# A change to a kernel

A Trainium2 kernel in raw Bass. Each change is traced through the code before it is run; then its result is given, and at the end why.

## The inputs

From the reference program:

~~~python
D_MODEL = 1024
BATCH = 1
SEQ = 256
DEPTH = 2
RET_HEADS = 4
RET_DK = 128
RET_DV = 128
RET_CHUNK = 128
ROPE_BASE = 10000.0
RET_QK_W = RET_HEADS * RET_DK
RET_V_W = RET_HEADS * RET_DV
POOL_WINDOWS = (2, 4, 8, 16)
POOL_GROUPS = 4
POOL_GROUP_DIM = 128
POOL_W = POOL_GROUPS * POOL_GROUP_DIM
SSM_HEADS = 16
SSM_HEAD_DIM = 64
SSM_INNER = SSM_HEADS * SSM_HEAD_DIM
SSM_GROUPS = 2
SSM_STATE = 128
SSM_CONV = 4
SSM_CHUNK = 128
SSM_XBC = SSM_INNER + 2 * SSM_GROUPS * SSM_STATE
FOX_HEADS = 4
FOX_HEAD_DIM = 128
FOX_BLOCK = 128
FOX_W = FOX_HEADS * FOX_HEAD_DIM
N_BRANCH = 4
D_FF = 2816
N_SUBLAYERS = 3
RMS_EPS = 1e-6
GN_EPS = 1e-5
IN_SIZES = (RET_QK_W, RET_QK_W, RET_V_W, RET_V_W, POOL_W, SSM_INNER, SSM_XBC, SSM_HEADS, FOX_W, FOX_W, FOX_W, FOX_HEADS, N_BRANCH * D_MODEL)
IN_WIDTH = 2 * RET_QK_W + 2 * RET_V_W + POOL_W + SSM_INNER + SSM_XBC + SSM_HEADS + 3 * FOX_W + FOX_HEADS + N_BRANCH * D_MODEL
F32 = jnp.float32
_drawn_inputs = setup_inputs
def setup_inputs(seed: int = 0) -> dict:
    key = jax.random.key(seed)
    ks = jax.random.split(key, 24)
    nrm = jax.random.normal
    L, D = DEPTH, D_MODEL
    dt0 = jnp.exp(jax.random.uniform(ks[15], (L, SSM_HEADS), minval=np.log(1e-3), maxval=np.log(1e-1)))
    return {
        "x": nrm(ks[0], (BATCH, SEQ, D), F32),
        "c": nrm(ks[1], (BATCH, D), F32),
        "w_ada": nrm(ks[2], (L, D, 3 * N_SUBLAYERS * D), F32) * D ** -0.5,
        "b_ada": nrm(ks[3], (L, 3 * N_SUBLAYERS * D), F32) * 0.01,
        "norm_pre": 1.0 + 0.05 * nrm(ks[4], (L, N_SUBLAYERS, D), F32),
        "norm_post": 1.0 + 0.05 * nrm(ks[5], (L, N_SUBLAYERS, D), F32),
        "w_ffn_in": nrm(ks[6], (L, 2, D, 2 * D_FF), F32) * D ** -0.5,
        "w_ffn_out": nrm(ks[7], (L, 2, D_FF, D), F32) * D_FF ** -0.5,
        "w_in": nrm(ks[8], (L, D, IN_WIDTH), F32) * D ** -0.5,
        "b_forget": 2.0 + 0.5 * nrm(ks[9], (L, FOX_HEADS), F32),
        "pool_w": nrm(ks[10], (L, POOL_GROUPS, POOL_GROUP_DIM, POOL_GROUP_DIM), F32) * POOL_GROUP_DIM ** -0.5,
        "pool_scale": 1.0 + 0.1 * nrm(ks[11], (L, POOL_W), F32),
        "conv_w": nrm(ks[12], (L, SSM_CONV, SSM_XBC), F32) * SSM_CONV ** -0.5,
        "conv_b": nrm(ks[13], (L, SSM_XBC), F32) * 0.01,
        "dt_bias": dt0 + jnp.log(-jnp.expm1(-dt0)),
        "a_log": jnp.log(jax.random.uniform(ks[14], (L, SSM_HEADS), minval=1.0, maxval=16.0)),
        "d_skip": 1.0 + 0.1 * nrm(ks[16], (L, SSM_HEADS), F32),
        "ssm_norm": 1.0 + 0.05 * nrm(ks[17], (L, SSM_INNER), F32),
        "w_ret_out": nrm(ks[18], (L, RET_V_W, D), F32) * RET_V_W ** -0.5,
        "w_pool_out": nrm(ks[19], (L, POOL_W, D), F32) * POOL_W ** -0.5,
        "w_ssm_out": nrm(ks[20], (L, SSM_INNER, D), F32) * SSM_INNER ** -0.5,
        "w_fox_out": nrm(ks[21], (L, FOX_W, D), F32) * FOX_W ** -0.5,
        "w_out": nrm(ks[22], (L, D, D), F32) * D ** -0.5,
    }
def setup_inputs(seed=0):
    import zlib
    import numpy as np
    out = dict(_drawn_inputs(seed))
    spreads = {}
    factors = {'conv_b': 8.0, 'd_skip': 3.166, 'ssm_norm': 3.044, 'b_ada': 2.692, 'pool_scale': 2.704}
    for name, (base, spread) in spreads.items():
        noise = np.random.default_rng([zlib.crc32(name.encode()), seed]).standard_normal(out[name].shape)
        drawn = base * np.exp(spread * noise) if base else spread * noise
        out[name] = __import__('jax').numpy.asarray(drawn.astype(out[name].dtype))
    for name, factor in factors.items():
        out[name] = (out[name] * factor).astype(out[name].dtype)
    return out
~~~

## The kernel

This version passes the check below. Parts that the changes do not touch are left out, as marked.

~~~python
from contextlib import ExitStack
import numpy as np
import concourse.bass as bass
from concourse import mybir
F32 = mybir.dt.float32
F32R = mybir.dt.float32r
I32 = mybir.dt.int32
ACT = mybir.ActivationFunctionType
ALU = mybir.AluOpType
AX_X = mybir.AxisListType.X
P = 128
D = 1024
T = 256
TT = T // P
KD = D // P
DEPTH = 2
FF = 2816
KF = FF // P
HEADS = 4
SH = 16
SHD = 64
HALF = 512
RMS_EPS = 1e-6
GN_EPS = 1e-5
NEG = -1e30
SUBS = 3 * DEPTH
UNITS = KF // 2
N_IN = 4 * UNITS
N_FFN = N_IN + KF
TAIL = 6
N_RAW = 8
N_HI = 7
C_RQ, C_RK, C_RV, C_RG, C_PU, C_SZ, C_XBC, C_DT, C_FQ, C_FK, C_FV, C_FF, C_GL = (
    0, 512, 1024, 1536, 2048, 2560, 3584, 5120, 5136, 5648, 6160, 6672, 6676)
MIX = [("fv", C_FV, 4, True), ("dtff", 0, 1, True), ("pu", C_PU, 4, False)]
# ... lines 36 to 45 left out
MIX_AT = [sum(m[2] for m in MIX[:i]) for i in range(len(MIX))]
WOUT = MIX_AT[-1] + MIX[-1][2]
N_MIX = WOUT + KD
MIX_OF = [i for i, m in enumerate(MIX) for _ in range(m[2])]
def at_unit(name, n=0):
    return [MIX_AT[i] for i, m in enumerate(MIX) if m[0] == name][n]
def after_unit(name, n=0):
    return [MIX_AT[i] + m[2] for i, m in enumerate(MIX) if m[0] == name][n]
EARLY = 3
FIRST_ORDER = [(u, q) for u in range(EARLY) for q in (0, 2)] + [(u, q) for u in range(EARLY) for q in (1, 3)]
FIRST_ORDER += [(u, q) for u in range(EARLY, UNITS) for q in range(4)]
def unit_of(s, c):
    return FIRST_ORDER[c] if s == 0 else (c // 4, c % 4)
def units_at(s, c, part, later):
    return [unit_of(s, c - later)[0]] if 0 <= c - later < N_IN and unit_of(s, c - later)[1] == part else []
COUNT = [N_MIX if s % 3 == 1 else N_FFN for s in range(SUBS)]
BASE = [sum(COUNT[:s]) for s in range(SUBS + 1)]
CHUNKS = BASE[SUBS]
def landings(g):
    s = max(i for i in range(SUBS) if BASE[i] <= g)
    return 2 if s % 3 == 1 and g - BASE[s] == at_unit("dtff") else 1
LANDED = [16 * sum(landings(h) for h in range(g % N_RAW, g + 1, N_RAW)) for g in range(CHUNKS)]
def splits_on_pool(g):
    s = max(i for i in range(SUBS) if BASE[i] <= g)
    c = g - BASE[s]
    return s % 3 == 1 and c in (15, 17, 19, 21, 23)
LO_COUNT = []
for _g in range(CHUNKS):
    LO_COUNT.append(1 + sum(splits_on_pool(h) == splits_on_pool(_g) for h in range(_g)))
PARTS = (1, 0, 2)
ADA_FIRST = 16
def ada_places(s):
    places = {}
    if s == 0:
        for i in range(ADA_FIRST, 24):
            places.setdefault(8 + i - ADA_FIRST, []).append((0, i))
    if s + 1 < SUBS:
        for i in range(24):
            c = int(50 + 2.1 * i) if s % 3 == 1 else int(16 + 1.75 * i) if s == 0 else 10 + 2 * i
            places.setdefault(c, []).append((s + 1, i))
    return places
ADA_AT = {step: (s, c) for s in range(SUBS) for c, steps in ada_places(s).items() for step in steps}
A_SUM_FFN = 34
ADA_ASKED = {}
_steps = [(0, i) for i in range(ADA_FIRST, 24)] + [(t, i) for t in range(1, SUBS) for i in range(24)]
for _m, _step in enumerate(_steps):
    if _m < 2:
# ... lines 93 to 96 left out
def ada_slice(w_ada, t, i):
    n, k = PARTS[i // 8], i % 8
    col = (t % 3) * 3 * D + n * D
    return w_ada[t // 3, k * P:(k + 1) * P, col:col + D]
K_ID, K_NEGT, K_ZERO, K_NEGF, K_T0, K_T1, K_COS, K_SIN, K_FIX, K_DEC = (
    0, 128, 256, 384, 512, 640, 768, 1024, 1280, 1344)
K_N = K_DEC + HEADS * 384
V_SSMN, V_PSC, V_CB, V_CW, V_B20, V_ALOG, V_DSK = (0, 8, 12, 24, 72, 92, 108)
V_N = 116
# ... lines 106 to 113 left out
    t[:, K_T1:K_T1 + P] = np.where(j <= i, 1.0, 0.0)
    half = P // 2
    inv = 10000.0 ** (-np.arange(half, dtype=np.float64) / half)
    ang = np.arange(T)[None, :] * inv.astype(np.float32).astype(np.float64)[:, None]
    t[:, K_COS:K_COS + T] = np.concatenate([np.cos(ang), np.cos(ang)], 0)
    t[:, K_SIN:K_SIN + T] = np.concatenate([-np.sin(ang), np.sin(ang)], 0)
    for g in range(4):
        w = 2 ** (g + 1)
        t[:, K_FIX + 16 * g:K_FIX + 16 * g + 16] = w / np.minimum(np.arange(16) + 1, w)
    for h in range(HEADS):
        gamma = 1.0 - 2.0 ** (-5.0 - h)
        q = np.arange(T)[None, :]
        for off, jj, qq in ((0, j, q), (T, j + P, q[:, P:])):
            rel = (qq - jj).astype(np.float64)
            blk = np.where(rel >= 0, gamma ** np.maximum(rel, 0.0), 0.0) * P ** -0.5
            t[:, K_DEC + 384 * h + off:K_DEC + 384 * h + off + blk.shape[1]] = blk
    return t
class Signal:
    def __init__(self, sem, per):
        self.sem, self.per = sem, per
    def at(self, turn, n):
        return turn * self.per + n
class Order:
    def __init__(self, eng, sem):
        self.eng, self.sem, self.n = eng, sem, 0
    def mark(self, ins):
        self.n += 1
        ins.then_inc(self.sem, 1)
        return self.n
    def need(self, n):
        self.eng.wait_ge(self.sem, n)
    def __call__(self, ins):
        self.need(self.mark(ins))
FIRST_STEPS = [(1, 0, k) for k in range(2, 8)] + [(0, 1, k) for k in range(8)] + [(1, 1, k) for k in range(8)]
FIRST_SHIFT, FIRST_SCALE, LATE_SHIFT = 6, 14, 22
def vector_table(b_forget, pool_scale, conv_w, conv_b, dt_bias, a_log, d_skip, ssm_norm):
    t = np.zeros((P, DEPTH, V_N), np.float32)
    for l in range(DEPTH):
        t[:, l, V_SSMN:V_SSMN + 8] = ssm_norm[l].reshape(8, P).T
        t[:, l, V_PSC:V_PSC + 4] = pool_scale[l].reshape(4, P).T
        t[:, l, V_CB:V_CB + 12] = conv_b[l].reshape(12, P).T
        t[:, l, V_CW:V_CW + 48] = conv_w[l].reshape(48, P).T
        t[:, l, V_B20:V_B20 + 16] = dt_bias[l]
        t[:, l, V_B20 + 16:V_B20 + 20] = b_forget[l]
        t[:, l, V_ALOG:V_ALOG + 16] = a_log[l]
        t[0:64, l, V_DSK:V_DSK + 8] = d_skip[l, 0::2]
        t[64:128, l, V_DSK:V_DSK + 8] = d_skip[l, 1::2]
    return t
def build(nc, x_d, c_d, w_ada, b_ada, norm_pre, norm_post, w_ffn_in, w_ffn_out, w_in, pool_w, w_ret_out, w_pool_out,
          w_ssm_out, w_fox_out, w_out, vecs_d, consts_d, out_d):
    with ExitStack() as ctx:
        ctx.enter_context(nc.allow_non_contiguous_dma(reason="small per-layer vectors"))
        cursor = [(nc.sbuf_base + 63) // 64 * 64]
        def at(name, shape, dt, offset):
            return nc.alloc_sbuf_tensor_at(name, shape, dt, offset=offset)
        def nbytes(shape):
            n = 4
            for s in shape[1:]:
                n *= s
            return (n + 31) // 32 * 32
        def sb(name, shape, dt=F32):
            off = cursor[0]
            cursor[0] += nbytes(shape)
            assert cursor[0] <= nc.sbuf_usable_end, (name, cursor[0])
            return at(name, shape, dt, off), off
        def sem(name):
            return ctx.enter_context(nc.semaphore(name))
        X, _ = sb("x_res", [P, TT, D])
        Y, _ = sb("y_tok", [P, TT, D])
        HH, _ = sb("h_hi", [P, KD, T], F32R)
        HL, _ = sb("h_lo", [P, KD, T], F32R)
        RAW, raw_off = sb("w_raw", [P, N_RAW, D])
        WL = at("w_lo", [P, N_RAW, D], F32R, raw_off)
        WH, _ = sb("w_hi", [P, N_HI, D], F32R)
        KC, _ = sb("consts", [P, K_N])
        VECS, _ = sb("vectors", [P, DEPTH, V_N])
        ACC, _ = sb("ada_acc", [P, 3 * D])
        SLAB, _ = sb("ada_slab", [P, 2, D])
        AROW, _ = sb("scale_row", [P, D])
        GROW, _ = sb("gate_row", [P, D])
        CS, _ = sb("c_silu", [P, KD])
        ONE, _ = sb("one", [P, 2])
        SY, _ = sb("y_square_sums", [P, 2 * TT])
        SX, _ = sb("x_square_sums", [P, 2 * TT])
        NV, _ = sb("newton_v", [P, 8])
        NT, _ = sb("newton_t", [P, 8])
        NH, _ = sb("newton_nh", [P, TT])
        SV, _ = sb("square_part", [P, TT])
        RT, _ = sb("root", [P, TT])
        EPS, _ = sb("eps", [P, 1])
        DUMMY, _ = sb("dummy", [P, 1])
        DG, dg_off = sb("rstd_diagonal", [P, TT, P])
        ZF = at("dt_by_feature", [P, T], F32, dg_off)
        AR = at("decay_rows", [P, T], F32R, dg_off)
        SEL, _ = sb("row_selector", [P, 20], F32R)
        RB, _ = sb("rstd_tok", [P, TT])
        TB, _ = sb("newton_tb", [P, TT])
        RSTD, _ = sb("rstd", [P, 8])
        RSSM, _ = sb("rstd_ssm", [P, TT])
# ... lines 213 to 217 left out
        DTV, _ = sb("dt", [P, 2, 16])
        DA, _ = sb("da", [P, 2, 64])
        AEXP, _ = sb("a_exp", [P, 20])
        ACUM, _ = sb("a_cum", [P, 2, 20])
        VMEAN, _ = sb("ret_v_mean", [P, TT, HEADS])
        MX, _ = sb("fox_max", [P, 2, HEADS])
        SUM, _ = sb("fox_sum", [P, 2, HEADS])
        RIN, _ = sb("fox_rsum", [P, 2, HEADS])
        work = cursor[0]
        cursor_work = [work]
        def wk(name, shape, dt=F32):
            off = cursor_work[0]
            cursor_work[0] += nbytes(shape)
            assert cursor_work[0] <= nc.sbuf_usable_end, (name, cursor_work[0])
            return at(name, shape, dt, off), off
        AH, _ = wk("act_hi", [P, KF, T], F32R)
        AL, _ = wk("act_lo", [P, KF, T], F32R)
        GS, _ = wk("gate_silu", [P, 2, 2, T])
        A32, _ = wk("act_full", [P, 2, 2, T])
        cursor_work[0] = work
        PSLAB, _ = wk("ada_slab_first", [P, ADA_FIRST, D])
        cursor_work[0] = work
        SZ, _ = wk("z_silu", [P, 8, T])
        XBC, xbc_off = wk("xbc", [P, 12, T])
        XDT, xdt_off = wk("x_dt", [P, TT, D])
        YSH = at("y_ssm_hi", [P, 8, T], F32R, xbc_off)
        YSL = at("y_ssm_lo", [P, 8, T], F32R, xdt_off)
        FQ, fq_off = wk("fox_q", [P, HEADS, T])
        FK, fk_off = wk("fox_k", [P, HEADS, T])
        FV, _ = wk("fox_v", [P, TT, HEADS * P])
        YFH = at("y_fox_hi", [P, HEADS, T], F32R, fq_off)
        YFL = at("y_fox_lo", [P, HEADS, T], F32R, fk_off)
        PU, pu_off = wk("pool_u", [P, HEADS, T])
        PW, pw_off = wk("pool_w1", [P, HEADS, T])
        YPH = at("y_pool_hi", [P, HEADS, T], F32R, pu_off)
        YPL = at("y_pool_lo", [P, HEADS, T], F32R, pw_off)
        RV = at("ret_v", [P, TT, HEADS * P], F32, pu_off)
        RG = at("ret_g", [P, HEADS, T], F32, pw_off)
        RQ, rq_off = wk("ret_q", [P, HEADS, T])
        RK, rk_off = wk("ret_k", [P, HEADS, T])
        YRH = at("y_ret_hi", [P, HEADS, T], F32R, rq_off)
        YRL = at("y_ret_lo", [P, HEADS, T], F32R, rk_off)
        GATE, gate_off = wk("gate", [P, TT, HALF])
        SWAP = at("rotary_swap", [P, HEADS, T], F32, gate_off)
        SCR, scr_off = wk("scratch", [P, 2, HEADS, 384])
        SCF = [at(f"scratch_t{b}", [P, HEADS, T], F32, scr_off + b * HEADS * 384 * 4) for b in range(2)]
        SQS = at("squares_ssd", [P, 8, T], F32, xdt_off)
        CB = at("c_b_products", [P, 2, 384], F32, rk_off)
        PM = at("pool_m", [P, P * HEADS], F32, rq_off)
        PS = ctx.enter_context(nc.psum_tensor("ps", [P, 8, HALF], F32))
        def quad(b):
            return PS[:, b:b + 2, :].rearrange("p b (h i) -> p (b h) i", h=2)
        def con(a, n):
            return KC[:, a:a + n]
        def vec(l, a, n=1):
            return VECS[:, l, a:a + n]
        ident = con(K_ID, P)
        one = ONE[:, 0:1]
        ones = one.to_broadcast([P, P])
        def part(n):
            return ACC[:, n * D:(n + 1) * D]
        landed = [sem(f"chunk_landed{s}") for s in range(N_RAW)]
        w_hi = sem("w_hi_split")
        w_lo = sem("w_lo_split")
        w_lo_pool = sem("w_lo_split_on_pool")
        w_used = sem("w_chunk_used")
        ada_landed = [sem(f"ada_landed{s}") for s in range(2)]
        ada_first = [sem(f"ada_first_landed{s}") for s in range(ADA_FIRST)]
        first_used = sem("ada_first_used")
        first_a_ps = sem("first_half_scale_row_in_psum")
        first_a_ok = sem("first_half_scale_row_ready")
        first_pre = [sem(f"first_pre_row_landed{s}") for s in range(2)]
        late_x = sem("second_half_x_scaled")
        ada_used = Signal(sem("ada_used"), 24)
        acc_zero = Signal(sem("ada_acc_zeroed"), 3)
        bias_landed = [Signal(sem(f"ada_bias_landed{n}"), 16) for n in range(3)]
        pre_landed = Signal(sem("pre_row_landed"), 16)
        post_landed = Signal(sem("post_row_landed"), 16)
        a_ps = Signal(sem("scale_row_in_psum"), 1)
        a_ok = Signal(sem("scale_row_ready"), 1)
        g_ps = Signal(sem("gate_row_in_psum"), 1)
        g_ok = Signal(sem("gate_row_ready"), 1)
        y0_ps = Signal(sem("y_first_tokens_in_psum"), 1)
        ysq_ok = Signal(sem("y_squared"), 4)
        yg_ok = Signal(sem("y_gated"), 4)
        x_ok = Signal(sem("x_updated"), 4)
        xsq_ok = Signal(sem("x_squared"), 4)
        yrt_ok = Signal(sem("y_root_ready"), 2)
        xrt_ok = Signal(sem("x_root_ready"), 2)
        part_ok = Signal(sem("square_part_ready"), 4)
        f_ok = Signal(sem("x_scaled_ready"), 2)
        t_ps = Signal(sem("h_in_psum"), 4)
        hh_ok = Signal(sem("h_hi_ready"), 4)
        hl_ok = Signal(sem("h_lo_ready"), 4)
        gs_ok = Signal(sem("gate_silu_ready"), UNITS)
        a32_ok = Signal(sem("act_full_ready"), UNITS)
        ah_ok = Signal(sem("act_hi_ready"), UNITS)
        al_ok = Signal(sem("act_lo_ready"), UNITS)
        fv_ok = Signal(sem("fox_v_ready"), 1)
        fq_ok = Signal(sem("fox_q_ready"), 1)
        fk_ok = Signal(sem("fox_k_ready"), 1)
# ... lines 319 to 405 left out
        N_SMALL = 2
        block = ctx.enter_context(nc.Block())
        @block.sync
        def _(sp):
# ... lines 410 to 418 left out
                def load(dst, src):
                    sp.dma_start(dst, src).then_inc(landed[r], 16)
# ... lines 421 to 435 left out
                    name, col, _, _ = MIX[MIX_OF[c]]
                    j = c - MIX_AT[MIX_OF[c]]
                    if name == "dtff":
                        v = raw[:, 0:KD * 20].rearrange("p (k n) -> p k n", k=KD)
                        load(v[:, :, 0:16], w_in[l, :, C_DT:C_DT + 16].rearrange("(k p) n -> p k n", p=P))
                        load(v[:, :, 16:20], w_in[l, :, C_FF:C_FF + 4].rearrange("(k p) n -> p k n", p=P))
                        return
                    w = {"ret": w_ret_out, "pool": w_pool_out, "ssm": w_ssm_out, "fox": w_fox_out}.get(name, w_in)
                    load(raw.rearrange("p (k n) -> p k n", k=2),
                         w[l, 2 * j * P:(2 * j + 2) * P, col:col + HALF].rearrange("(k p) n -> p k n", p=P))
            def early_slab(i):
                sp.dma_start(SLAB[:, i % 2, :], ada_slice(w_ada, 0, i)).then_inc(ada_landed[i % 2], 16)
            def bias(t, n, order):
                sp.wait_ge(acc_zero.sem, acc_zero.at(t, order + 1))
                col = (t % 3) * 3 * D + n * D
                sp.dma_start(part(n)[0:1, :], b_ada[t // 3:t // 3 + 1, col:col + D]).then_inc(bias_landed[n].sem, 16)
            def pre_row(t):
                if t == 1:
                    sp.wait_ge(late_x, 2)
                else:
                    sp.wait_ge(f_ok.sem, f_ok.at(t - 1, 2))
                sp.dma_start(AROW[:], norm_pre[t // 3, t % 3, :].partition_broadcast(P)).then_inc(pre_landed.sem, 16)
            def post_row(t):
                if t:
                    sp.wait_ge(yg_ok.sem, yg_ok.at(t - 1, 4))
                sp.dma_start(GROW[:], norm_post[t // 3, t % 3, :].partition_broadcast(P)).then_inc(post_landed.sem, 16)
            small_inputs = [(VECS[:], vecs_d, small_landed), (KC[:, P:K_DEC], consts_d[:, P:K_DEC], small_landed),
                            (KC[:, K_DEC:K_N], consts_d[:, K_DEC:K_N], dec_landed)]
            def first_slabs(n, half, pair):
                ks = slice(2 * pair * P, (2 * pair + 2) * P)
                col = PARTS[n] * D + half * HALF
                sp.dma_start(PSLAB[:, 8 * n + 2 * pair:8 * n + 2 * pair + 2, half * HALF:(half + 1) * HALF],
                             w_ada[0, ks, col:col + HALF].rearrange("(k p) n -> p k n", p=P))\
                    .then_inc(ada_first[8 * n + 4 * half + pair], 16)
            def first_row(half):
                cs = slice(half * HALF, (half + 1) * HALF)
                sp.dma_start(AROW[:, cs], norm_pre[0, 0:1, cs].partition_broadcast(P)).then_inc(first_pre[half], 16)
            sp.dma_start(CS[:], c_d.rearrange("a (k p) -> p (a k)", p=P)).then_inc(c_landed, 16)
            for tt in range(TT):
                sp.dma_start(X[:, tt, :], x_d[0, tt * P:(tt + 1) * P, :]).then_inc(x_landed[tt], 16)
            first_slabs(0, 0, 0)
            for order, n in enumerate(PARTS):
                bias(0, n, order)
            for pair in range(1, 4):
                first_slabs(0, 0, pair)
            sp.dma_start(KC[:, 0:P], consts_d[:, 0:P]).then_inc(ident_landed, 16)
            first_row(0)
            for pair in range(4):
                first_slabs(1, 0, pair)
            for g in range(3):
                chunk(g)
            first_slabs(0, 1, 0)
            first_slabs(0, 1, 1)
            chunk(3)
            first_slabs(0, 1, 2)
            first_slabs(0, 1, 3)
            first_row(1)
            first_slabs(1, 1, 0)
            first_slabs(1, 1, 1)
            chunk(4)
            first_slabs(1, 1, 2)
            first_slabs(1, 1, 3)
            for g in range(5, N_RAW):
                chunk(g)
            early_slab(ADA_FIRST)
            early_slab(ADA_FIRST + 1)
            for s in range(SUBS):
                l = s // 3
# ... lines 504 to 527 left out
        def _(pe):
            mm = pe.matmul
            def weights(g):
                pe.wait_ge(w_lo_pool if splits_on_pool(g) else w_lo, LO_COUNT[g])
                return WH[:, g % N_HI, :], WL[:, g % N_RAW, :]
            def tok(tt):
                return slice(tt * P, (tt + 1) * P)
# ... lines 535 to 551 left out
                def halves(kk, t):
                    k = 4 * (q % 2) + kk
                    cs = slice(kk * T + t * P, kk * T + (t + 1) * P)
                    return PS[:, bank, t * T:(t + 1) * T], k, cs
# ... lines 556 to 567 left out
            def rows_out(wh, wl, hi, lo, k, tt, first, last):
                for half in range(2):
                    out = PS[:, 4 + 2 * tt + half, :]
                    cs = slice(half * HALF, (half + 1) * HALF)
                    mm(out, hi[:, k, tok(tt)], wh[:, cs], start=first, stop=False)
                    mm(out, hi[:, k, tok(tt)], wl[:, cs], start=False, stop=False)
                    ins = mm(out, lo[:, k, tok(tt)], wh[:, cs], start=False, stop=last)
                return ins
# ... lines 576 to 592 left out
            def shifts(b, tt):
                if tt == 0:
                    pe.wait_ge(ada_used.sem, ada_used.at(b, 16))
                else:
                    pe.wait_ge(ysq_ok.sem, ysq_ok.at(b - 1, 4))
                for k in range(KD):
                    mm(PS[:, 2 * tt + k // 4, (k % 4) * P:(k % 4 + 1) * P], part(0)[:, k * P:(k + 1) * P], ones,
                             start=(k % 4 == 0), stop=False)
            def h_turn(b, tt):
                pe.wait_ge(f_ok.sem, f_ok.at(b, tt + 1))
                for half in range(2):
                    for k in range(4 * half, 4 * half + 4):
                        ins = mm(PS[:, 2 * tt + half, (k % 4) * P:(k % 4 + 1) * P], Y[:, tt, k * P:(k + 1) * P], DG[:, tt, :],
                                 start=False, stop=(k % 4 == 3))
                    ins.then_inc(t_ps.sem, 1)
            def scale_sums(t, bank):
                pe.wait_ge(ada_used.sem, ada_used.at(t, 8))
                for half in range(2):
                    cs = slice(half * HALF, (half + 1) * HALF)
                    ins = mm(PS[:, bank + half, :], ones, part(1)[:, cs], start=True, stop=True)
                ins.then_inc(a_ps.sem, 1)
            def first_scale_row():
                pe.wait_ge(bias_landed[1].sem, bias_landed[1].at(0, 16))
                mm(PS[:, 4, :], ones, part(1)[:, 0:HALF], start=True, stop=False)
                for k in range(KD):
                    if k % 2 == 0:
                        pe.wait_ge(ada_first[k // 2], 16)
                    ins = mm(PS[:, 4, :], CS[:, k:k + 1].to_broadcast([P, P]), PSLAB[:, k, 0:HALF], start=False,
                             stop=(k == KD - 1))
                ins.then_inc(first_a_ps, 1)
            def late_scale_row():
                pe.wait_ge(first_used, FIRST_SCALE)
                pe.wait_ge(hl_ok.sem, hl_ok.at(0, 2))
                mm(PS[:, 6, :], ones, part(1)[:, HALF:D], start=True, stop=True).then_inc(a_ps.sem, 1)
            def first_pair_of_shifts():
                pe.wait_ge(ada_first[8], 16)
                pe.wait_ge(xsq_ok.sem, xsq_ok.at(0, 4))
                for tt in range(TT):
                    for k in range(4):
                        for i in range(2):
                            mm(PS[:, 6 + tt, k * P:(k + 1) * P], PSLAB[:, 8 + i, k * P:(k + 1) * P],
                               CS[:, i:i + 1].to_broadcast([P, P]), start=(k == 0 and i == 0), stop=False)
            def first_turn(half, tt):
                if half == 0:
                    pe.wait_ge(f_ok.sem, f_ok.at(0, tt + 1))
                else:
                    pe.wait_ge(late_x, tt + 1)
                for k in range(4):
                    cs = slice(half * HALF + k * P, half * HALF + (k + 1) * P)
                    mm(PS[:, 6 + tt, k * P:(k + 1) * P], Y[:, tt, cs], DG[:, tt, :], start=(half == 1 and k == 0), stop=False)
            def first_shifts(half, tt):
                pe.wait_ge(first_used, FIRST_SHIFT if half == 0 else LATE_SHIFT)
                for k in range(4):
                    cs = slice(half * HALF + k * P, half * HALF + (k + 1) * P)
                    ins = mm(PS[:, 6 + tt, k * P:(k + 1) * P], part(0)[:, cs], ones, start=False, stop=(k == 3))
                ins.then_inc(t_ps.sem, 1)
            def gate_sums(t):
                pe.wait_ge(ada_used.sem, ada_used.at(t, 24))
                for half in range(2):
                    cs = slice(half * HALF, (half + 1) * HALF)
                    ins = mm(PS[:, 4 + half, :], ones, part(2)[:, cs], start=True, stop=True)
                ins.then_inc(g_ps.sem, 1)
            def gate_row_sums(b):
                pe.wait_ge(yg_ok.sem, yg_ok.at(b - 1, 2))
                pe.wait_ge(xsq_ok.sem, xsq_ok.at(b, 2))
                gate_sums(b)
            def ffn(s):
                f = 2 * (s // 3) + (s % 3) // 2
                if s:
# ... lines 662 to 678 left out
                def before(k):
                    if k == 0:
                        if s + 1 < SUBS:
                            pe.wait_ge(a_ok.sem, a_ok.at(s + 1, 1))
                        else:
                            pe.wait_ge(g_ok.sem, g_ok.at(s, 1))
                    if k % 2 == 0:
                        pe.wait_ge(al_ok.sem, al_ok.at(f, k // 2 + 1))
                out_chunks(s, N_IN, KF, AH, AL, before)
            def scores(q, k, h):
                mm(PS[:, 4 + h, 0:T], k[:, h, 0:P], q[:, h, :], start=True, stop=True)
                return mm(PS[:, 4 + h, T:384], k[:, h, P:T], q[:, h, P:T], start=True, stop=True)
            def weighted(v, s, h):
                out = quad(4)[:, h, :]
                mm(out, v[:, 0, h * P:(h + 1) * P], s[:, h, 0:T], start=True, stop=False)
                return mm(out[:, P:T], v[:, 1, h * P:(h + 1) * P], s[:, h, T:384], start=False, stop=True)
            def decay_rows(h, out):
                return mm(out, SEL[0:64, h:h + 1].to_broadcast([64, P]), AR[0:64, :], start=True, stop=True)
            def merged_turn(layer, p):
                bank = 4 if p == 0 else 0
                for k in range(4):
                    for tt in range(TT):
                        col = (k % 2) * T + tt * P
                        ins = pe.transpose(PS[:, bank + k // 2, col:col + P],
                                           Y[:, tt, p * HALF + k * P:p * HALF + (k + 1) * P], ident)
                ins.then_inc(mt_ps.sem, 1)
# ... lines 705 to 840 left out
            def token_chunk(g, j, banks, hi, lo, kn, tts, ks):
                wh, wl = weights(g)
                for kk in ks:
                    k = len(ks) * j + kk
                    cs = slice(kk * HALF, (kk + 1) * HALF)
                    for tt in tts:
                        out = PS[:, banks + tt, :]
                        mm(out, hi[:, k, tok(tt)], wh[:, cs], start=(k == 0), stop=False)
                        mm(out, hi[:, k, tok(tt)], wl[:, cs], start=False, stop=False)
                        ins = mm(out, lo[:, k, tok(tt)], wh[:, cs], start=False, stop=(k == kn - 1))
                return ins
            def mixer(s):
# ... lines 853 to 872 left out
                for i, (name, col, n, by_token) in enumerate(MIX):
                    if name == "fv":
                        continue
                    pair = i % 2
                    for j in range(n):
                        c = MIX_AT[i] + j
                        g = BASE[s] + c
                        mixer_core(layer, c)
                        if name == "dtff":
# ... lines 882 to 887 left out
                            ins.then_inc(w_used, 1)
                            freed[pair] = (z_ok, 1)
                            continue
                        if j == 0 and freed[pair] is not None:
                            sig, count = freed[pair]
                            pe.wait_ge(sig.sem, sig.at(layer, count))
                        if by_token:
                            hi, lo = HH, HL
                            if name in acts:
                                hi, lo, ready = acts[name]
                                if j == 0 and col == 0:
                                    pe.wait_ge(ready.sem, ready.at(layer, 1))
                            token_chunk(g, j, 2 * pair, hi, lo, 2 * n, (0, 1), range(2)).then_inc(w_used, 1)
                            continue
                        wh, wl = weights(g)
                        for kk in range(2):
                            k = 2 * j + kk
                            for t in range(4):
                                out = PS[:, 2 * pair + t // 2, (t % 2) * T:(t % 2 + 1) * T]
                                cs = slice(kk * HALF + t * P, kk * HALF + (t + 1) * P)
                                mm(out, wh[:, cs], HH[:, k, :], start=(k == 0 and t % 2 == 0), stop=False)
# ... lines 909 to 911 left out
                    if name == "gate":
                        n_gate += 1
                        freed[pair] = (gate_ok, n_gate)
                    elif name == "pool":
                        n_pool += 1
                        freed[pair] = (pooled_out, n_pool)
                    elif name in ("ssm", "fox", "ret"):
                        n_mul += 1
                        freed[pair] = (gmul_ok, n_mul)
                    elif name == "xbc":
                        n_xbc += 1
                        freed[pair] = (conv_ok, n_xbc)
                    elif name == "sz":
                        n_sz += 1
                        freed[pair] = (sz_ok, n_sz)
                    elif name in ("rq", "rk"):
                        freed[pair] = (rcos_ok, 1 if name == "rq" else 2)
                    elif name != "dtff":
                        freed[pair] = ({"pu": pu_ok, "fq": fq_ok, "fk": fk_ok, "rv": rv_ok, "rg": rg_ok}[name], 1)
                def before(k):
                    mixer_core(layer, WOUT + k)
                    if k % 4 == 0:
                        pe.wait_ge(ml_ok.sem, ml_ok.at(layer, k // 4 + 1))
# ... lines 935 to 949 left out
        def _(act):
            fn = act.activation
            state = {"next": 0}
            def split_to(g):
                while state["next"] <= min(g, CHUNKS - 1):
                    n = state["next"]
                    state["next"] += 1
                    act.wait_ge(landed[n % N_RAW], LANDED[n])
                    if n >= N_HI:
                        act.wait_ge(w_used, n - N_HI + 1)
                    width = KD * 20 if landings(n) == 2 else D
                    fn(WH[:, n % N_HI, 0:width], RAW[:, n % N_RAW, 0:width], ACT.Copy).then_inc(w_hi, 1)
            def done(g):
                act.wait_ge(w_used, g)
            def slabs_of(s, c):
                for t, i in ADA_ASKED.get((s, c), ()):
                    m = 24 * t + i - ADA_FIRST
                    act.wait_ge(ada_used.sem, ada_used.at(t, i - 1))
                    act.dma_start(SLAB[:, m % 2, :], ada_slice(w_ada, t, i)).then_inc(ada_landed[m % 2], 16)
# ... lines 969 to 1007 left out
            def parts(b, which, tt):
                if b == 0:
                    return tt + 1
                return 2 + 4 * (b - 1) + (2 * tt if b < SUBS else tt) + which + 1
            def h_hi(b, tt):
                for half in range(2):
                    act.wait_ge(t_ps.sem, t_ps.at(b, 2 * tt + half + 1))
                    fn(HH[:, 4 * half:4 * half + 4, tt * P:(tt + 1) * P],
                       PS[:, 2 * tt + half, :].rearrange("p (k t) -> p k t", k=4), ACT.Copy).then_inc(hh_ok.sem, 1)
            def first_h_hi(half):
                for tt in range(TT):
                    act.wait_ge(t_ps.sem, t_ps.at(0, 2 * half + tt + 1))
                    fn(HH[:, 4 * half:4 * half + 4, tt * P:(tt + 1) * P], PS[:, 6 + tt, :].rearrange("p (k t) -> p k t", k=4),
                       ACT.Copy).then_inc(hh_ok.sem, 1)
# ... lines 1022 to 1037 left out
            def ffn(s):
                f = 2 * (s // 3) + (s % 3) // 2
                for c in range(N_FFN - TAIL):
                    g = BASE[s] + c
                    for u in units_at(s, c, 1, 1):
# ... lines 1043 to 1045 left out
                        elif s == 0:
                            act.wait_ge(ada_used.sem, ada_used.at(0, ADA_FIRST))
                        bank = 2 * u if s == 0 and u < EARLY else 2 * (u % 2)
                        fn(GS[:, u % 2, :, :], PS[:, bank, :].rearrange("p (a t) -> p a t", a=2), ACT.Silu)\
# ... lines 1050 to 1059 left out
            def mixer(s):
                layer = s // 3
                n_gate, n_sz, n_xbc = 0, 0, 0
                for c in range(N_MIX - TAIL):
                    g = BASE[s] + c
                    ended = [i for i, m in enumerate(MIX) if MIX_AT[i] + m[2] == c]
                    if ended:
                        i = ended[0]
                        name, col, _, _ = MIX[i]
                        pair = i % 2
                        both = PS[:, 2 * pair:2 * pair + 2, :]
                        tiles = quad(2 * pair)
                        if name == "fv":
                            done(g)
# ... lines 1074 to 1099 left out
                        if name in ("rq", "rk"):
# ... lines 1101 to 1103 left out
                            else:
                                act.wait_ge(rot_ok.sem, rot_ok.at(layer, 1))
                            fn(SWAP[0:64, :, :], PS[64:128, 2 * pair:2 * pair + 2, :].rearrange("p b (h i) -> p (b h) i", h=2),
                               ACT.Copy)
                            fn(SWAP[64:128, :, :], PS[0:64, 2 * pair:2 * pair + 2, :].rearrange("p b (h i) -> p (b h) i", h=2),
                               ACT.Copy).then_inc(swap_ok.sem, 1)
                        if name == "gate":
# ... lines 1111 to 1181 left out
            def merged_hi(layer, p):
                act.wait_ge(mt_ps.sem, mt_ps.at(layer, p + 1))
                fn(YSH[:, 4 * p:4 * p + 4, :], quad(4 if p == 0 else 0), ACT.Copy).then_inc(mh_ok.sem, 1)
# ... lines 1185 to 1196 left out
                    ffn(s)
        @block.vector
        def _(dve):
            chain = Order(dve, dve_order)
            state = {"next": 0}
            def split_to(g):
                while state["next"] <= min(g, CHUNKS - 1):
                    n = state["next"]
                    state["next"] += 1
                    if splits_on_pool(n):
                        continue
                    dve.wait_ge(w_hi, n + 1)
                    width = KD * 20 if landings(n) == 2 else D
                    dve.tensor_tensor(WL[:, n % N_RAW, 0:width], RAW[:, n % N_RAW, 0:width], WH[:, n % N_HI, 0:width],
                                      ALU.subtract).then_inc(w_lo, 1)
            def done(g):
                dve.wait_ge(w_used, g)
            def ada_step(t, i):
                n, k = PARTS[i // 8], i % 8
                m = 24 * t + i
                m -= ADA_FIRST
                dve.wait_ge(ada_landed[m % 2], 16 * (m // 2 + 1))
                slab = SLAB[:, m % 2, :]
                if k == 0:
                    dve.wait_ge(bias_landed[n].sem, bias_landed[n].at(t, 16))
                else:
                    dve.wait_ge(ada_used.sem, ada_used.at(t, i))
                dve.scalar_tensor_tensor(part(n), slab, CS[:, k:k + 1], part(n), ALU.mult, ALU.add)\
                    .then_inc(ada_used.sem, 1)
            def first_steps(a, b):
                for m in range(a, b):
                    n, half, k = FIRST_STEPS[m]
                    cs = slice(half * HALF, (half + 1) * HALF)
                    dve.wait_ge(ada_first[8 * n + 4 * half + k // 2], 16)
                    dve.wait_ge(bias_landed[PARTS[n]].sem, bias_landed[PARTS[n]].at(0, 16))
                    if m:
                        dve.wait_ge(first_used, m)
                    dve.scalar_tensor_tensor(part(PARTS[n])[:, cs], PSLAB[:, 8 * n + k, cs], CS[:, k:k + 1],
                                             part(PARTS[n])[:, cs], ALU.mult, ALU.add).then_inc(first_used, 1)
            def first_scale_row(half):
                cs = slice(half * HALF, (half + 1) * HALF)
                dve.wait_ge(first_pre[half], 16)
                if half == 0:
                    dve.wait_ge(first_a_ps, 1)
                else:
                    dve.wait_ge(a_ps.sem, a_ps.at(0, 1))
                dve.scalar_tensor_tensor(AROW[:, cs], PS[:, 4 + 2 * half, :], 1.0, AROW[:, cs], ALU.add, ALU.mult)\
                    .then_inc(a_ok.sem if half else first_a_ok, 1)
            def first_x_scale(half, tt):
                cs = slice(half * HALF, (half + 1) * HALF)
                if tt == 0:
                    if half == 0:
                        dve.wait_ge(first_a_ok, 1)
                    else:
                        dve.wait_ge(a_ok.sem, a_ok.at(0, 1))
                ins = dve.tensor_tensor(Y[:, tt, cs], X[:, tt, cs], AROW[:, cs], ALU.mult)
                if half:
                    ins.then_inc(late_x, 1)
            def first_h_lo(half):
                for tt in range(TT):
                    dve.wait_ge(hh_ok.sem, hh_ok.at(0, 2 * half + tt + 1))
                    hs = slice(4 * half, 4 * half + 4)
                    ts = slice(tt * P, (tt + 1) * P)
                    dve.tensor_tensor(HL[:, hs, ts], PS[:, 6 + tt, :].rearrange("p (k t) -> p k t", k=4), HH[:, hs, ts],
                                      ALU.subtract).then_inc(hl_ok.sem, 1)
            def scale_row(t, bank):
                dve.wait_ge(a_ps.sem, a_ps.at(t, 1))
                dve.wait_ge(pre_landed.sem, pre_landed.at(t - 1, 16))
                row = AROW[:].rearrange("p (b n) -> p b n", b=2)
                dve.scalar_tensor_tensor(row, PS[:, bank:bank + 2, :], 1.0, row, ALU.add, ALU.mult).then_inc(a_ok.sem, 1)
            def gate_row(t):
                dve.wait_ge(g_ps.sem, g_ps.at(t, 1))
                dve.wait_ge(post_landed.sem, post_landed.at(t, 16))
                row = GROW[:].rearrange("p (b n) -> p b n", b=2)
                dve.scalar_tensor_tensor(row, PS[:, 4:6, :], 1.0 if t % 3 == 1 else 0.5, row, ALU.mult, ALU.mult)\
                    .then_inc(g_ok.sem, 1)
            def negative_half(tt, sums):
                nh = NH[:, tt:tt + 1]
                chain(dve.tensor_scalar(nh, sums[:, 2 * tt:2 * tt + 1], -0.5 / D, -0.5 * RMS_EPS, ALU.mult, ALU.add))
            def root(tt, sums):
                nh, r, t = NH[:, tt:tt + 1], RB[:, tt:tt + 1], TB[:, tt:tt + 1]
                chain(dve.scalar_tensor_tensor(nh, sums[:, 2 * tt + 1:2 * tt + 2], -0.5 / D, nh, ALU.mult, ALU.add))
                return nh, r, t
            def refined(nh, r, t, tt):
                chain(dve.reciprocal(r, RT[:, tt:tt + 1]))
                chain(dve.scalar_tensor_tensor(t, r, nh, r, ALU.mult, ALU.mult))
                chain(dve.scalar_tensor_tensor(r, t, 1.5, r, ALU.add, ALU.mult))
            def y_gate(b, tt):
                s = b - 1
                if tt == 0:
                    dve.wait_ge(y0_ps.sem, y0_ps.at(s, 1))
                    dve.wait_ge(g_ok.sem, g_ok.at(s, 1))
                else:
                    done(BASE[s + 1])
                for half in (1, 0):
                    if half == 0:
                        dve.wait_ge(ysq_ok.sem, ysq_ok.at(s, 2 * tt + 1))
                    cs = slice(half * HALF, (half + 1) * HALF)
                    dve.tensor_tensor(Y[:, tt, cs], PS[:, 4 + 2 * tt + half, :], GROW[:, cs], ALU.mult).then_inc(yg_ok.sem, 1)
            def x_update(b, tt):
                s = b - 1
                negative_half(tt, SY)
                dve.wait_ge(ysq_ok.sem, ysq_ok.at(s, 2 * tt + 2))
                regs = root(tt, SY)
                dve.wait_ge(yrt_ok.sem, yrt_ok.at(s, tt + 1))
                refined(*regs, tt)
                for half in range(2):
                    dve.wait_ge(yg_ok.sem, yg_ok.at(s, 2 * tt + 2 - half))
                    cs = slice(half * HALF, (half + 1) * HALF)
                    dve.scalar_tensor_tensor(X[:, tt, cs], Y[:, tt, cs], RB[:, tt:tt + 1], X[:, tt, cs], ALU.mult, ALU.add)\
                        .then_inc(x_ok.sem, 1)
            def x_scale(b, tt):
                if tt == 0:
                    dve.wait_ge(a_ok.sem, a_ok.at(b, 1))
                for half in range(2):
                    dve.wait_ge(x_ok.sem, x_ok.at(b - 1, 2 * tt + half + 1))
                    cs = slice(half * HALF, (half + 1) * HALF)
                    dve.tensor_tensor(Y[:, tt, cs], X[:, tt, cs], AROW[:, cs], ALU.mult)
            def x_root(b, tt):
                dve.wait_ge(xsq_ok.sem, xsq_ok.at(b, 2 * tt + 1))
                negative_half(tt, SX)
                dve.wait_ge(xsq_ok.sem, xsq_ok.at(b, 2 * tt + 2))
                regs = root(tt, SX)
                dve.wait_ge(xrt_ok.sem, xrt_ok.at(b, tt + 1))
                refined(*regs, tt)
            def x_diagonal(b, tt):
                if b == 0 and tt == 0:
                    dve.wait_ge(ident_landed, 16)
                dve.tensor_scalar(DG[:, tt, :], ident, RB[:, tt:tt + 1], None, ALU.mult).then_inc(f_ok.sem, 1)
            def h_lo(b, tt, halves=(0, 1)):
                for half in halves:
                    n = 2 * tt + half + 1
                    dve.wait_ge(hh_ok.sem, hh_ok.at(b, n))
                    hs = slice(4 * half, 4 * half + 4)
                    ts = slice(tt * P, (tt + 1) * P)
                    dve.tensor_tensor(HL[:, hs, ts], PS[:, 2 * tt + half, :].rearrange("p (k t) -> p k t", k=4),
                                      HH[:, hs, ts], ALU.subtract).then_inc(hl_ok.sem, 1)
# ... lines 1334 to 1405 left out
            def merged_lo(layer, p):
                dve.wait_ge(mh_ok.sem, mh_ok.at(layer, p + 1))
                dve.tensor_tensor(YSL[:, 4 * p:4 * p + 4, :], quad(4 if p == 0 else 0), YSH[:, 4 * p:4 * p + 4, :],
                                  ALU.subtract).then_inc(ml_ok.sem, 1)
            def newton(src, v, r, t, scale, eps):
                chain(dve.tensor_scalar(v, src, scale, eps, ALU.mult, ALU.add))
                chain(dve.tensor_scalar(r.bitcast(I32), v.bitcast(I32), -0.5, float(0x5f3759df), ALU.mult, ALU.add))
                for it in range(3):
                    chain(dve.scalar_tensor_tensor(t, r, -0.5, r, ALU.mult, ALU.mult))
                    chain(dve.scalar_tensor_tensor(t, t, 1.0, v, ALU.mult, ALU.mult))
                    ins = dve.scalar_tensor_tensor(r, t, 1.5, r, ALU.add, ALU.mult)
                    if it < 2:
                        chain(ins)
                return ins
            def mixer(s):
# ... lines 1421 to 1423 left out
                for c in range(N_MIX - TAIL):
                    g = BASE[s] + c
                    ended = [i for i, m in enumerate(MIX) if MIX_AT[i] + m[2] == c]
                    if ended:
                        i = ended[0]
                        name, col, _, _ = MIX[i]
                        pair = i % 2
                        tiles = quad(2 * pair)
                        if name in ("xbc", "rq", "rk"):
                            split_to(g + 4)
# ... lines 1434 to 1638 left out
            dve.wait_ge(first_used, LATE_SHIFT)
            dve.sem_inc(ada_used.sem, ADA_FIRST)
            split_to(5)
            first_h_lo(1)
# ... lines 1643 to 1650 left out
            def split(g):
                if g >= CHUNKS:
                    return
                pool.wait_ge(w_hi, g + 1)
                width = KD * 20 if landings(g) == 2 else D
                pool.tensor_tensor(WL[:, g % N_RAW, 0:width], RAW[:, g % N_RAW, 0:width], WH[:, g % N_HI, 0:width],
                                   ALU.subtract).then_inc(w_lo_pool, 1)
            def zero(t, n):
                pool.memset(part(n), 0.0).then_inc(acc_zero.sem, 1)
            def cleared(s):
                if s + 1 == SUBS:
                    return
                pool.wait_ge(a_ps.sem, a_ps.at(s, 1))
                zero(s + 1, 1)
                pool.wait_ge(t_ps.sem, t_ps.at(s, 4))
                zero(s + 1, 0)
            def gate_cleared(s):
                if s + 1 == SUBS:
                    return
                pool.wait_ge(g_ps.sem, g_ps.at(s, 1))
                zero(s + 1, 2)
            def ffn(s):
                cleared(s)
                gate_cleared(s)
# ... lines 1675 to 1677 left out
                def widen(dst, src, g0, w):
                    pool.tensor_tensor(dst[:, g0:HEADS, w:T], src[:, g0:HEADS, w:T], src[:, g0:HEADS, 0:T - w], ALU.add)
                    chain(pool.tensor_copy(dst[:, g0:HEADS, 0:w], src[:, g0:HEADS, 0:w]))
# ... lines 1681 to 1689 left out
            def masked_products(layer, q):
                pool.wait_ge(lm_ok.sem, lm_ok.at(layer, q + 1))
                if q == 0:
                    pool.wait_ge(cb_ok.sem, cb_ok.at(layer, 1))
                sc = SCR[:, q % 2]
                pool.tensor_tensor(sc, sc, CB[:, q // 2, :].unsqueeze(1).to_broadcast([P, 4, 384]), ALU.mult)\
                    .then_inc(m_ok.sem, 1)
            def ssd_gate(layer, q):
                pool.wait_ge(ydx_ok.sem, ydx_ok.at(layer, q + 1))
                if q == 0:
                    pool.wait_ge(sz_ok.sem, sz_ok.at(layer, 2))
                pool.tensor_tensor(SZ[:, 2 * q:2 * q + 2, :], SZ[:, 2 * q:2 * q + 2, :], XBC[:, 2 * q:2 * q + 2, :],
                                   ALU.mult).then_inc(ys_ok.sem, 1)
            def rotate(layer, n):
                dst = RK if n else RQ
                pool.wait_ge(swap_ok.sem, swap_ok.at(layer, n + 1))
                chain(pool.tensor_tensor(SWAP[:], SWAP[:], con(K_SIN, T).unsqueeze(1).to_broadcast([P, HEADS, T]), ALU.mult))
                pool.wait_ge(rcos_ok.sem, rcos_ok.at(layer, n + 1))
                pool.tensor_tensor(dst[:], dst[:], SWAP[:], ALU.add).then_inc(rot_ok.sem, 1)
            def squares_summed(layer):
                pool.wait_ge(ssm_sq.sem, ssm_sq.at(layer, 1))
                chain(pool.tensor_tensor(SQS[:, 0:4, :], SQS[:, 0:4, :], SQS[:, 4:8, :], ALU.add))
                chain(pool.tensor_tensor(SQS[:, 0:2, :], SQS[:, 0:2, :], SQS[:, 2:4, :], ALU.add))
                pool.tensor_tensor(SQS[:, 0, :], SQS[:, 0, :], SQS[:, 1, :], ALU.add).then_inc(ssq_ok.sem, 1)
            def merge(layer, n):
                half = slice((n % 2) * HALF, (n % 2 + 1) * HALF)
                pool.wait_ge(gmul_ok.sem, gmul_ok.at(layer, n + 1))
                pool.tensor_tensor(Y[:, :, half], Y[:, :, half], GATE[:], ALU.add).then_inc(merged.sem, 1)
# ... lines 1718 to 1746 left out
_INS = ["x", "c", "w_ada", "b_ada", "norm_pre", "norm_post", "w_ffn_in", "w_ffn_out", "w_in", "pool_w", "w_ret_out",
        "w_pool_out", "w_ssm_out", "w_fox_out", "w_out"]
_SMALL = ["b_forget", "pool_scale", "conv_w", "conv_b", "dt_bias", "a_log", "d_skip", "ssm_norm"]
def kernel(**inputs):
# ... lines 1751 to 1754 left out
    for name in _INS:
        a = np.ascontiguousarray(inputs[name])
        arrays[f"in_{name}"] = a
        args.append(nc.dram_tensor(f"in_{name}", a.shape, mybir.dt.from_np(a.dtype), kind="ExternalInput").ap())
    vectors = vector_table(*(np.asarray(inputs[name]) for name in _SMALL))
    arrays["in_vectors"] = vectors
    args.append(nc.dram_tensor("in_vectors", vectors.shape, F32, kind="ExternalInput").ap())
    table = constant_table()
    arrays["in_consts"] = table
    args.append(nc.dram_tensor("in_consts", table.shape, F32, kind="ExternalInput").ap())
    args.append(nc.dram_tensor("out", (1, T, D), F32, kind="ExternalOutput").ap())
# ... lines 1766 to 1769 left out
~~~

## The check

Each version is built for the chip and then run in the instruction-level simulator with its race detector on. The run must end, and the outputs must be finite and agree with the reference within bounds. A version can fail by a data race, a semaphore race, a deadlock, NaN or inf, wrong values, a read of memory that it has not written, or a refusal by the build. The simulator fills memory that was never written with NaN and refuses most reads of bytes that still belong to an earlier tile.

## Change 1, to the kernel above

~~~diff
--- before.py
+++ after.py
@@ -282,7 +282,7 @@
         w_lo_pool = sem("w_lo_split_on_pool")
         w_used = sem("w_chunk_used")
         ada_landed = [sem(f"ada_landed{s}") for s in range(2)]
-        ada_first = [sem(f"ada_first_landed{s}") for s in range(ADA_FIRST)]
+        ada_first = [sem(f"ada_first_landed{s}") for s in range(8)]
         first_used = sem("ada_first_used")
         first_a_ps = sem("first_half_scale_row_in_psum")
         first_a_ok = sem("first_half_scale_row_ready")
@@ -466,7 +466,7 @@
                 col = PARTS[n] * D + half * HALF
                 sp.dma_start(PSLAB[:, 8 * n + 2 * pair:8 * n + 2 * pair + 2, half * HALF:(half + 1) * HALF],
                              w_ada[0, ks, col:col + HALF].rearrange("(k p) n -> p k n", p=P))\
-                    .then_inc(ada_first[8 * n + 4 * half + pair], 16)
+                    .then_inc(ada_first[4 * n + pair], 16)
             def first_row(half):
                 cs = slice(half * HALF, (half + 1) * HALF)
                 sp.dma_start(AROW[:, cs], norm_pre[0, 0:1, cs].partition_broadcast(P)).then_inc(first_pre[half], 16)
@@ -625,7 +625,7 @@
                 pe.wait_ge(hl_ok.sem, hl_ok.at(0, 2))
                 mm(PS[:, 6, :], ones, part(1)[:, HALF:D], start=True, stop=True).then_inc(a_ps.sem, 1)
             def first_pair_of_shifts():
-                pe.wait_ge(ada_first[8], 16)
+                pe.wait_ge(ada_first[4], 16)
                 pe.wait_ge(xsq_ok.sem, xsq_ok.at(0, 4))
                 for tt in range(TT):
                     for k in range(4):
@@ -1227,7 +1227,7 @@
                 for m in range(a, b):
                     n, half, k = FIRST_STEPS[m]
                     cs = slice(half * HALF, (half + 1) * HALF)
-                    dve.wait_ge(ada_first[8 * n + 4 * half + k // 2], 16)
+                    dve.wait_ge(ada_first[4 * n + k // 2], 16 * (half + 1))
                     dve.wait_ge(bias_landed[PARTS[n]].sem, bias_landed[PARTS[n]].at(0, 16))
                     if m:
                         dve.wait_ge(first_used, m)
~~~

### Trace

1. The diff, hunk by hunk.
   - Hunk 1: `ada_first` shrinks from 16 semaphores to 8.
   - Hunk 2: `first_slabs` (sync queue, into PSLAB) increments `ada_first[4 * n + pair]`, formerly `8 * n + 4 * half + pair`.
   - Hunk 3: `first_pair_of_shifts` on the tensor engine waits on index 4, formerly 8, still for 16.
   - Hunk 4: `first_steps` on the vector engine waits on `4 * n + k // 2` for `16 * (half + 1)`.
   - PSLAB, its addresses, the PSUM banks and the arithmetic are untouched.

2. Are all indices in range? `first_slabs` runs with n in {0, 1} and pair 0 to 3, so the indices are 0 to 7. On the vector side FIRST_STEPS starts at (1, 0, 2), index 4 + 1 = 5 for 16. A middle trip, (0, 1, 0), gives index 0 for 32. The last, (1, 1, 7), gives index 7 for 32. With 8 semaphores every index exists.

3. Does any unchanged reader use the old numbering? `first_scale_row` on the tensor engine has `pe.wait_ge(ada_first[k // 2], 16)`, indices 0 to 3, for PSLAB slabs k = 0 to 7 and columns 0 to 511. These are n = 0, half 0, and the new numbering keeps them there. `first_pair_of_shifts` reads PSLAB 8 and 9, which are n = 1, pair 0, now index 4. The names match their data.

4. Can the totals be reached? Each semaphore receives two DMAs, half 0 and half 1, each of 16, so 32 in all. The half-1 waits ask for 32, and 32 needs both DMAs complete. No printed wait starves, and the half-1 waits are sound.

5. What can satisfy a half-0 wait of 16? Semaphore 0 serves as the example. The sync block issues `first_slabs(0, 0, 0)`, the three biases, pairs 1 to 3, the identity load, `first_row(0)`, `first_slabs(1, 0, pair)` four times, `chunk(0)` to `chunk(2)`, then `first_slabs(0, 1, 0)`. That last DMA also increments semaphore 0. The tensor engine's wait for 16 there is meant to cover only the first DMA.

6. Does anything hold the second DMA back until the first has landed, or until the wait has passed? `first_slabs` contains no wait. `first_row` contains none. `bias` waits on `acc_zero`, which Pool's memset raises and which says nothing of a slab landing. The body of `chunk` is partly left out (lines 410 to 418 and 421 to 435), but chunks 0 to 2 are first fills of RAW slots 0 to 2; the printed `load` holds only the start and its increment. No printed line makes the sync queue wait for `ada_first`, `first_a_ps` or `first_used` before the half-1 slabs.

7. Does the common queue order the increments? The Trainium skill's DMA page states that a transfer runs on up to 16 engines that finish independently, that completion is not FIFO per issuing engine, and that an intermediate value does not tell which bytes have landed. It warns that two DMAs in flight sharing one semaphore can pass a wait for the first through early completions of the second. So semaphore 0 at 16 may be, for example, 12 increments from half 0 and 4 from half 1. The wait no longer identifies its increments.

8. Which waits are exposed?
   - Tensor engine: semaphores 0 to 3 for 16 in `first_scale_row`. Their second incrementers are `first_slabs(0, 1, 0)` to `(0, 1, 3)`.
   - Tensor engine: semaphore 4 for 16 in `first_pair_of_shifts`, with `first_slabs(1, 1, 0)` as its second.
   - Vector engine: semaphores 5 to 7 for 16 in steps 0 to 5, with `first_slabs(1, 1, 1)` to `(1, 1, 3)` as theirs.

   The tensor wait on 4 also follows `xsq_ok`, and the vector steps may run late, so half-1 DMAs can well be issued before those waits pass. In the old numbering each of these waits had a semaphore with exactly one DMA, so 16 meant all of it.

9. Could the other shared semaphores show this pattern to be harmless? `landed[r]` for `dtff` takes two DMAs, but `landings` counts 2 and LANDED asks for both. The two halves of the scale row keep separate `first_pre` semaphores. `early_slab` uses one semaphore per slot, and later slabs wait on `ada_used` before reuse. None leaves an earlier threshold open to a later unordered DMA.

10. Weighing. Arithmetic, indices and totals are right, so neither a hang nor a refusal is indicated. The fault is structural: eight half-0 waits for 16 can be met by increments of either of two unordered DMAs. That exists on every schedule as a missing order, whereas a read of a slab not yet landed needs an unlucky interleaving. The forecast is that the race detector reports a semaphore race on `ada_first`. An unseen wait in `chunk` is the only residual doubt.

Verdict before the run: it fails with a semaphore race (chance of passing: 8 in 100).

### Result

The version failed with a semaphore race.

~~~text
SemaphoreRace: SP (I-152) increments semaphore 114:ada_first_landed0 from 16 to 32 and is not ordered after PE (I-1208)'s wait for it >= 16, which can be met by SP (I-133) (incremented it to 16) and also by this update: on hardware the wait may pass after either.
~~~

## Trying a fix

Steps 5 to 8 found this: SP's I-152, likely `first_slabs(0, 1, 0)`, raises `ada_first_landed0` from 16 to 32, unordered after I-133's increment or PE I-1208's wait. Each half-1 issue must follow its half-0 landing; one wait in `first_slabs` covers all eight semaphores.

~~~diff
--- before.py
+++ after.py
@@ -463,4 +463,6 @@
                             (KC[:, K_DEC:K_N], consts_d[:, K_DEC:K_N], dec_landed)]
             def first_slabs(n, half, pair):
+                if half:
+                    sp.wait_ge(ada_first[4 * n + pair], 16)
                 ks = slice(2 * pair * P, (2 * pair + 2) * P)
                 col = PARTS[n] * D + half * HALF
~~~

The second increment of each semaphore now comes after the first one is complete, which is enough for every wait for 16, on PE or on DVE. The new SP wait asks only for a DMA that SP issued earlier, and those DMAs wait on no later work, so no cycle arises. The totals stay at 32. The small remaining risk is a left-out reader of `ada_first` or a second fault that the first hid. Chance of passing: 94 in 100.

The patched version passed the check.

The run confirms that the added SP wait, with the eight semaphores and the other hunks kept, satisfies the checker; it was not run on a chip. The patch cures the fault. "Each half-1 issue must follow its half-0 landing" is too strong, since an order after the waits for 16 would also do. SP gives up issuing a half-1 slab, and what its queue holds behind it, before the matching half-0 slab lands.

## Why change 1 failed

On a DMA completion semaphore, an increment that a `>=` wait does not count has to be ordered after that wait or after the increments that it counts; the message reports that the order after the wait is missing, and the Trainium skill's DMA page warns that two DMAs in flight on one semaphore can meet a wait meant for the first. Before the change each semaphore of `ada_first` had one DMA, so 16 meant that DMA whole. A run on the chip could give wrong values, since the matmul could read parts of PSLAB still unwritten; that is not run.

The trace in hindsight. The real cause was reached. Steps 5 to 7 decided it.

Step 10 is false where it says "eight half-0 waits for 16". There are eight semaphores, but the waits number 4 in `first_scale_row`, 1 in `first_pair_of_shifts` and 6 for FIRST_STEPS 0 to 5, so 11. Step 8 is false where it says that the tensor wait on 4 follows `xsq_ok`: in `first_pair_of_shifts` the wait on `ada_first` stands before the wait on `xsq_ok`. The wait on 4 is exposed all the same, because no printed line orders the half-1 DMA after it or after the landing of the half-0 DMA.

The result settles the doubt about an unseen wait in `chunk` as far as semaphore 0 goes: the checker found no order there. Step 9's clearance of `landed` and of the slab semaphores rests partly on left-out lines. The other exposed waits of step 8 were not confirmed one by one, since the message names one and the patched version orders all eight semaphores at once.

To carry over. When a change merges DMA completion semaphores, check for each lower threshold whether the later DMA's issue is ordered after the wait on that threshold has passed, or after the increments that the wait counts have landed. Reachable totals alone do not show it.
